# A change to a kernel

A Trainium2 kernel in raw Bass. Each change is traced through the code before it is run; then its result is given, and at the end why.

## The inputs

From the reference program:

~~~python
D_MODEL = 1024
BATCH = 1
SEQ = 256
DEPTH = 1
N_META = 16
ATTN_HEADS = 4
ATTN_HEAD_DIM = 64
ATTN_VALUE_DIM = 2 * ATTN_HEAD_DIM
ATTN_WIDTH = ATTN_HEADS * ATTN_VALUE_DIM
CONV_WIDTH = D_MODEL - ATTN_WIDTH
CONV_K = 3
MIX_WIDTH = ATTN_WIDTH + CONV_WIDTH
IN_PROJ_WIDTH = 3 * ATTN_WIDTH + 3 * CONV_WIDTH
N_EXPERTS = 16
EC_CAPACITY_FACTOR = 2
D_FF_EXPERT = 2 * D_MODEL
ROPE_THETA = 10000.0
Q_BLOCK = 128
NORM_EPS = 1e-6
N_BRANCHES = 4
BRANCH_WIDTH = 512
D_FF = 4 * D_MODEL
DN_HEADS = 4
DN_HEAD_DIM = 128
DN_CONV = 4
DN_CHUNK = 64
MLA_HEADS = 4
MLA_Q_RANK = 256
MLA_KV_RANK = 128
MLA_NOPE = 128
MLA_ROPE = 64
MLA_V = 128
MLA_QK_DIM = MLA_NOPE + MLA_ROPE
SG_GROUPS = 4
SG_GROUP_DIM = 128
SG_CHUNK = 128
FOX_HEADS = 4
FOX_HEAD_DIM = 128
D_IN = sum(IN_SPLITS)
_drawn_inputs = setup_inputs
def setup_inputs(seed=0):
    out = dict(first_inputs(seed))
    for name, value in second_inputs(seed + 1).items():
        if name != "x":
            out[name + "_2"] = value
    return out
def setup_inputs(seed=0):
    import zlib
    import numpy as np
    out = dict(_drawn_inputs(seed))
    spreads = {}
    factors = {'lambda_q1': 8.0,
     'attn_subln_g': 3.729,
     'ffn_norm_g': 3.964,
     'mla_q_norm_g_2': 6.351,
     'mla_kv_norm_g_2': 3.432,
     'mla_qk_q_g_2': 6.075,
     'mla_qk_k_g_2': 6.016,
     'fox_q_norm_g_2': 4.181,
     'fox_k_norm_g_2': 4.613,
     'dn_out_norm_g_2': 3.466,
     'sg_v_norm_g_2': 4.938,
     'sg_b_s_2': 3.411}
    for name, (base, spread) in spreads.items():
        noise = np.random.default_rng([zlib.crc32(name.encode()), seed]).standard_normal(out[name].shape)
        drawn = base * np.exp(spread * noise) if base else spread * noise
        out[name] = __import__('jax').numpy.asarray(drawn.astype(out[name].dtype))
    for name, factor in factors.items():
        out[name] = (out[name] * factor).astype(out[name].dtype)
    return out
~~~

## The kernel

This version passes the check below. Parts that the changes do not touch are left out, as marked.

~~~python
from contextlib import ExitStack
from itertools import cycle
import numpy as np
import concourse.bass as bass
from concourse import mybir
F32 = mybir.dt.float32
F32R = mybir.dt.float32r
I32 = mybir.dt.int32
ALU = mybir.AluOpType
ACT = mybir.ActivationFunctionType
AX = mybir.AxisListType.X
P = 128
D = 1024
L = 272
NM = 16
# ... lines 16 to 18 left out
TT = [(16, 128), (144, 128), (0, 16)]
# ... lines 20 to 32 left out
V_MIXG, V_CONV, V_SUB, V_LAM, V_WR = 0, 8, 20, 21, 277
# ... lines 34 to 79 left out
class Signals:
# ... lines 81 to 89 left out
    def mark(self, name, *event, by=1):
        self.count[name] = self.count.get(name, 0) + by
        if not self.final:
            assert event not in self.value, event
        self.value[event] = (name, self.count[name])
        return self.sem(name), by
    def at(self, *event):
        if not self.final:
            return None, 0
        name, n = self.value[event]
        return self.sem(name), n
    def now(self, name):
        return self.sem(name), self.count.get(name, 0)
# ... lines 103 to 105 left out
    def wait_ge(self, sem, value):
        if sem is not None and self.reached.get(sem.name, 0) < value:
            self.e.wait_ge(sem, value)
            self.reached[sem.name] = value
class Rehearsal:
    def then_inc(self, sem, by):
        return self
# ... lines 113 to 117 left out
    def wait_ge(self, sem, value):
        return self
# ... lines 120 to 125 left out
        before, self.held[bank] = self.held.get(bank), tile
        self.where[tile] = bank
        return before
    def of(self, *tile):
        return self.where.get(tile, 0)
def bc(ap, axis, n):
    a = ap.unsqueeze(axis)
    shape = list(a.shape)
    shape[axis] = n
    return a.broadcast_to(shape)
class Memory:
    def __init__(self, nc):
# ... lines 138 to 141 left out
        self.cst = cst = sb("cst", 0, NCST)
        self.vec = vec = sb("vec", 992, 416)
        self.gbc = sb("gbc", 1408, 1024)
        hx = 2432
        self.H = sb("H", hx, 3072).rearrange("p (t d) -> p t d", t=3)
# ... lines 147 to 152 left out
        self.ident = cst[:, C_ID:C_ID + 128]
# ... lines 154 to 166 left out
        self.ss, self.rs, self.mhalf = small(4), small(4), small(16)
# ... lines 168 to 173 left out
        self.fr = small(16)
# ... lines 175 to 186 left out
        at = [ring0]
# ... lines 188 to 195 left out
        at[0] = ring0 + 2048 * (WH_SLOT + 2)
# ... lines 197 to 208 left out
        at[0] = mix0
        self.qraw, self.t1, self.t2 = take("qraw", 2 * L, 2), take("t1", 2 * L, 2), take("t2", 2 * L, 2)
        at[0] = ar0
        self.XN = take("XN", 3072, 3)
        self.V = sb("V", ar0, 3 * 512).rearrange("p (a b) -> p a b", a=3)
        self.hnT = take("hnT", 8 * L, 8)
        junk0 = at[0]
        self.junk = take("junk", 1024)
        self.hnp = [sb("hnhi", at[0], 8 * L, F32R).rearrange("p (a b) -> p a b", a=8), hnlo]
# ... lines 218 to 223 left out
        at[0] = ar0
# ... lines 225 to 228 left out
        at[0] = ar0 + 6272
# ... lines 230 to 235 left out
        hi = sb("XNhi", xn0, 2048, F32R).rearrange("p (t c) -> p t c", t=2)
        lo = [sb("XNlo0", xn0 + 2048, 1024, F32R), sb("XNlo1", hx + 2048, 1024, F32R)]
        self.XNp = [[hi[:, ti, :] for ti in range(2)], lo]
        at[0] = ring0
# ... lines 240 to 250 left out
        at[0] = raw0 + 1024 * RAW
        KW = take("KW", NK2 + NW2)
        self.KW, self.KT, self.VW = KW, KW[:, 0:NK2], KW[:, NK2:NK2 + NW2]
        at[0] = ring0 + 2048 * WP_SLOT
# ... lines 255 to 316 left out
        at[0] = big0
# ... lines 318 to 324 left out
        at[0] = big0 + 16384 + 4 * 256
        self.rope_q, self.rope_k = take("ropeq", 256, 4, 2), take("ropek", 256, 4, 2)
        self.KR, self.kr_w = take("KR", 128, 2), take("krw", 128, 4)
        self.ZD, self.ZB = take("ZD", 256), take("ZB", 256)
# ... lines 329 to 335 left out
        w, hi, lo = (v.rearrange("p (k c) -> p k c", k=8) for v in (self.ring[i], self.wh[j % 5], self.ring_lo[i]))
# ... lines 337 to 340 left out
        at = (0, 2048, 2048, 0)[i] + m * 256
# ... lines 342 to 356 left out
def pe_program(pe, m, sig, banks):
    e, at, mark = pe.e, sig.at, sig.mark
    PS, ident = m.PS, m.ident
    def room(bank, *tile):
        before = banks.put(bank, *tile)
        if before is not None:
            pe.wait_ge(*at("out", *before))
        return bank
    def idle_run(n, bank, a, b):
# ... lines 366 to 372 stand in the diff
            b = room(2 * ti + half, "hnT1", ti, half)
            pe.wait_ge(*at("xn1", ti))
            for k in range(4):
                c = half * 4 + k
                ins = e.transpose(PS[:, b, k * 128:k * 128 + n], m.XN[0:n, ti, c * 128:c * 128 + 128], ident[0:n, 0:n])
            ins.then_inc(*mark("pe_turn", "in", "hnT1", ti, half))
    def first(j):
        pe.wait_ge(*at("first hi", j))
        pe.wait_ge(*at("first lo", j))
        return m.first_piece(j)[1:]
    def proj(tile, bank, j):
        b = room(bank, *tile)
        hi = m.first_piece(j)[1]
# ... lines 386 to 399 stand in the diff
        pe.wait_ge(*at("out", "kq", n))
        pe.wait_ge(*at("rotm"))
        e.matmul(PS[:, b, 0:L], m.rotm, m.qraw[:, n % 2, :], start=True, stop=True).then_inc(*mark("pe_proj", "in", "rot", n))
    def meta_values():
        c0, n = TT[2]
        b = room(6, "V", 2)
        for i in range(4, 6):
            pe.wait_ge(*at("w", i))
        for k in range(2):
            for g in range(4):
                o = (2 * (g % 2) + k) * 512
                ins = e.matmul(PS[32 * g:32 * g + n, b, :], m.hnT[:, 2 * g + k, c0:c0 + n],
                               m.ring[4 + g // 2][:, o:o + 512], start=(k == 0), stop=(k == 1), tile_position=(0, 32 * g))
        ins.then_inc(*mark("pe_proj", "in", "V", 2))
    def value_piece(p):
        hi, lo = first(8 + p)
        for ti, (c0, n) in enumerate(TT[:2]):
            b = room(6 + ti, "V", ti) if p == 0 else 6 + ti
            for k2 in range(2):
                k = 2 * p + k2
                for q, w in ((0, hi), (1, hi), (0, lo)):
                    ins = e.matmul(PS[:, b, :], m.hnp[q][:, k, c0:c0 + n], w[:, k2, :],
                                   start=(k == 0 and w is hi and q == 0), stop=(k == 7 and w is lo))
            if p == 3:
# ... lines 424 to 430 stand in the diff
    for n in range(8):
        proj(("kq", n), n % 4, n).then_inc(*mark("pe_proj", "in", "kq", n))
        if n == 4:
            meta_values()
        if n > 0:
            rotate(n - 1)
    def scores(u):
        ti, h = divmod(u, 4)
# ... lines 439 to 448 left out
        c0, n = TT[ti]
        for i in range(2):
# ... lines 451 to 455 left out
            e.matmul(PS[0:n, b, 0:L], m.qT[rows, h, c0:c0 + n], m.kT[rows, h, :], start=True, stop=True).then_inc(*mark("pe_attn", "in", "s", u, i))
    def turn_probs(u):
# ... lines 458 to 460 left out
        for kt, (k0, kn) in enumerate(TT):
            ins = e.transpose(PS[0:kn, b, kt * 128:kt * 128 + n], m.Am[0:n, u % 2, k0:k0 + kn], ident[0:n, 0:n])
        ins.then_inc(*mark("pe_attn", "in", "AT", u))
    def values(u):
        ti, h = divmod(u, 4)
        n = TT[ti][1]
# ... lines 467 to 470 left out
        if ti == 2:
            for kt, (k0, kn) in enumerate(TT):
# ... lines 473 to 477 left out
        for kt, (k0, kn) in enumerate(TT):
# ... lines 479 to 481 left out
    def turn_out(ti):
        c0, n = TT[ti]
        b = room(5 if ti < 2 else 4, "oT", ti)
        pe.wait_ge(*at("o normed", ti))
        if ti == 2:
            e.transpose(PS[:, b, 0:128], m.O[:, 2, 0:128], ident).then_inc(*mark("pe_attn", "in", "oT", 2))
            return
        for h in range(4):
            ins = e.transpose(PS[:, b, h * 128:h * 128 + n], m.O[0:n, ti, h * 128:h * 128 + 128], ident[0:n, 0:n])
        ins.then_inc(*mark("pe_attn", "in", "oT", ti))
# ... lines 492 to 499 left out
    for u in range(9):
# ... lines 501 to 506 left out
        if u == 7:
            turn_out(0)
# ... lines 509 to 513 left out
    def out_tile(ti, db, bank):
        c0, n = TT[ti]
        b = room(bank, "wo", ti, db)
        pe.wait_ge(*at("out", "oT", ti))
        for c in range(8):
# ... lines 519 to 523 left out
            ins = e.matmul(PS[0:n, b, :], m.mixT[:, c, c0:c0 + n], w[:, o:o + 512], start=(c == 0), stop=(c == 7))
        ins.then_inc(*mark("pe_out", "in", "wo", ti, db))
    def turn_rows(ti, b0, b1):
        c0, n = TT[ti]
        for half in range(2):
            b = room((b0, b1)[half], "hnT2", ti, half)
            pe.wait_ge(*(at("out", "wo", ti, half) if ti < 2 else at("meta rows")))
            for k in range(4):
                c = half * 4 + k
                ins = e.transpose(PS[:, b, k * 128:k * 128 + n], m.H[0:n, ti, c * 128:c * 128 + 128], ident[0:n, 0:n])
# ... lines 534 to 541 stand in the diff
    for c in range(4):
        for g in range(4):
            ch, db = 4 * (g % 2) + c, g // 2
            w = m.ring[ring_slot(12 + ch // 2)]
            o = (ch % 2) * 1024 + db * 512
            ins = e.matmul(PS[32 * g:32 * g + n, b, :], m.mixT[:, ch, c0:c0 + n], w[:, o:o + 512], start=(c == 0), stop=(c == 3),
# ... lines 548 to 554 left out
    def logits(ti, bank):
        c0, n = TT[ti]
        b = room(bank, "lg", ti)
        pe.wait_ge(*at("router gains"))
        for k in range(8):
            pe.wait_ge(*at("out", "hnT2", ti, k // 4))
            ins = e.matmul(PS[0:n, b, 0:16], m.hnT[:, k, c0:c0 + n], m.wr[:, k, :], start=(k == 0), stop=(k == 7))
# ... lines 562 to 566 left out
    for ti, (c0, n) in enumerate(TT):
        pe.wait_ge(*at("aff", ti))
        ins = e.transpose(PS[0:16, b, c0:c0 + n], m.af[0:n, ti, :], ident[0:n, 0:n])
    ins.then_inc(*mark("pe_out", "in", "affT"))
    b = room(7, "ranksT")
    idle_run(5, 0, ident, m.cst[:, 0:512])
    pe.wait_ge(*at("ranks"))
    for ti, (c0, n) in enumerate(TT[:2]):
        ins = e.transpose(PS[0:n, b, ti * 16:ti * 16 + 16], m.aT[0:16, c0:c0 + n], ident[0:16, 0:16])
    ins.then_inc(*mark("pe_out", "in", "ranksT"))
    misc = cycle((5, 6, 7))
    def gather(c):
        for half in range(2):
            b = room((4, 6)[c % 2] + half, "xg", c, half)
            for ti in range(2):
                pe.wait_ge(*at("xn hi", ti))
                pe.wait_ge(*at("xn lo", ti))
                pe.wait_ge(*at("slots", half, ti))
                for q in range(2):
                    ins = e.matmul(PS[:, b, 0:272], m.XNp[q][ti][:, c * 128:c * 128 + 128], m.S[:, ti, 8 * half:8 * half + 8, :],
                                   start=(ti == 0 and q == 0), stop=(ti == 1 and q == 1))
            ins.then_inc(*mark("pe_moe", "in", "xg", c, half))
# ... lines 589 to 607 left out
    def gates(p):
        b = room(next(misc), "gt", p)
        for ti in range(2):
            pe.wait_ge(*at("gated", p, ti))
            ins = e.transpose(PS[:, b, ti * 128:ti * 128 + 128], m.GA[:, ti, :], ident)
# ... lines 613 to 621 left out
    def turn_hidden(ex):
        for q in range(2):
            b = room(next(misc), "ht", ex, q)
            pe.wait_ge(*at("out", "gu", ex, q, 1))
            for i in range(4):
                ins = e.transpose(PS[:, b, i * 128:i * 128 + 128], m.SL[:, q, i * 128:i * 128 + 128], ident)
# ... lines 628 to 658 left out
    def tile3(b, K, lhs, rhs):
        for k in range(K):
            for q, (p1, p2) in enumerate(PASSES):
# ... lines 662 to 670 left out
    def tile_early(i, bank):
        v = [x.rearrange("p (k c) -> p k c", k=8) for x in piece(P_QKV + i)]
        b = room(bank, "qkv", i)
        for k in range(8):
            pe.wait_ge(*at("early hi", k))
            pe.wait_ge(*at("early lo", k))
            for q, (p1, p2) in enumerate(PASSES):
# ... lines 678 to 680 left out
        hi, lo = (x.rearrange("p (k c) -> p k c", k=8) for x in piece(n))
# ... lines 682 to 699 left out
    for i in range(EARLY):
        tile_early(i, 4 + i % 4).then_inc(*mark("pe_c_proj", "in", "qkv", i))
        if i == 2:
# ... lines 703 to 705 left out
            e.matmul(PS[:, b, 0:256], m.ones, m.ZD, start=True, stop=True).then_inc(*mark("pe_norm", "in", "scales"))
# ... lines 707 to 731 left out
    for ti in range(2):
# ... lines 733 to 756 left out
    for ti in range(2):
        for w, (src, name) in enumerate(((m.N[:, ti, 0:4], "qn"), (m.N[:, ti, 4:8], "kn"), (m.KB[:, ti], "kb"), (m.QD[:, ti], "qd"))):
# ... lines 759 to 762 left out
        for ti in range(2):
# ... lines 764 to 855 left out
    for ti in range(2):
# ... lines 857 to 859 left out
        ti, r0 = c // 2, 64 * (c % 2)
# ... lines 861 to 897 left out
        for ti in range(2):
# ... lines 899 to 908 left out
        for ti in range(2):
# ... lines 910 to 928 left out
        fox, h, ti = UNITS[u]
# ... lines 930 to 944 left out
    def turn_scores(u):
        ti = UNITS[u][2]
        b = room(next(rot), "pt", u)
        pe.wait_ge(*at("probs", u))
        for kt in range(ti + 1):
            ins = e.transpose(PS[:, b, kt * 128:kt * 128 + 128], m.SCs[u % 4][:, kt * 128:kt * 128 + 128], ident)
        ins.then_inc(*mark("pe_attn2", "in", "pt", u))
    def value(u):
        fox, h, ti = UNITS[u]
# ... lines 954 to 995 left out
    def quad(k, last, acts, w, name):
        for db in range(2):
            for ti in range(2):
                b = room(4 + 2 * ti + db, name, ti, db) if k == 0 else 4 + 2 * ti + db
                for q, (p1, p2) in enumerate(PASSES):
# ... lines 1001 to 1011 left out
    for j in range(4):
        b = room(j, "h2", j)
        for k2 in range(2):
            for ti in range(2):
                pe.wait_ge(*at("out", "h2o", ti, j // 2))
                c = 256 * j + 128 * k2
                ins = e.transpose(PS[:, b, 256 * k2 + 128 * ti:256 * k2 + 128 * ti + 128], m.H[:, ti, c:c + 128], ident)
        ins.then_inc(*mark("pe_norm", "in", "h2", j))
    for i in range(32):
        tile_sides(P_FF1 + i, "ff1", i).then_inc(*mark("pe_ff", "in", "ff1", i))
    for i in range(32):
        w = piece(P_FF2 + i)
        pe.wait_ge(*at("ff hi", i))
        pe.wait_ge(*at("ff lo", i))
        quad(i, 31, m.fh, w, "ff2").then_inc(*mark("pe_merge", "in", "ff2", 1, 1) if i == 31 else mark("pe_ff", "ff2 used", i))
# ... lines 1027 to 1036 stand in the diff
    for ti, (c0, n) in enumerate(TT):
        act.wait_ge(*at("x", ti))
        act.wait_ge(*now("act_norm"))
        e.activation(m.junk[0:n, :], H[0:n, ti, :], ACT.Square, accum_out=m.ss[0:n, ti:ti + 1]).then_inc(*mark("act_norm", "ss1", ti))
    def first_hi(j):
        w, hi, lo = m.first_piece(j)
# ... lines 1043 to 1047 left out
        e.copy(hi, w).then_inc(*mark("act_first", "first hi", j))
    def rows_hi(ti):
        c0, n = TT[ti]
        for half in range(2):
            k4 = slice(4 * half, 4 * half + 4)
            act.wait_ge(*at("out", "hnT1", ti, half))
            e.copy(m.hnp[0][:, k4, c0:c0 + n], m.hnT[:, k4, c0:c0 + n]).then_inc(*mark("act_norm", "hn hi", ti, half))
# ... lines 1055 to 1060 left out
    for n in range(8):
# ... lines 1062 to 1068 left out
        if n == 4:
            act.wait_ge(*at("in", "V", 2))
            e.copy(m.V[0:NM, 2, :], PS[96:96 + NM, banks.of("V", 2), :]).then_inc(*mark("act_proj", "V quarter"))
        if n == 3:
            act.wait_ge(*at("angle"))
            e.activation(m.sinN.rearrange("p t c -> p (t c)"), m.rr, ACT.Sin).then_inc(*mark("act_norm", "sin"))
            act.wait_ge(*at("angle cos"))
            e.activation(m.cosN.rearrange("p t c -> p (t c)"), m.kk, ACT.Sin).then_inc(*mark("act_norm", "cos"))
            act.wait_ge(*at("lambda sums"))
            e.activation(m.l3, m.l2, ACT.Exp).then_inc(*mark("act_norm", "lambda exps"))
    for j in range(12, 15):
        first_hi(j)
    def turned_probs(u):
# ... lines 1082 to 1086 left out
        src = PS[:, b, 0:256].rearrange("p (k c) -> p k c", k=2)[:, :, 0:n]
        e.copy(m.AT[:, u % 2, 0:2, 0:n], src).then_inc(*mark("act_attn", "AT half", u))
        e.copy(m.AT[0:NM, u % 2, 2, 0:n], PS[0:NM, b, 256:256 + n]).then_inc(*mark("act_attn", "out", "AT", u))
# ... lines 1090 to 1112 left out
    for ti in range(2):
# ... lines 1114 to 1128 left out
    def square(ti):
        n = TT[ti][1]
        act.wait_ge(*at("in", "conv", 11))
        act.wait_ge(*now("act_out"))
        e.activation(m.junk[0:n, :], H[0:n, ti, :], ACT.Square, accum_out=m.ss[0:n, ti:ti + 1]).then_inc(*mark("act_out", "ss2", ti))
# ... lines 1134 to 1137 left out
    def normed_turned(ti):
        c0, n = TT[ti]
        b = banks.of("hnT2", ti, 0)
        act.wait_ge(*at("in", "hnT2", ti, 0))
        src = PS[:, b, :].rearrange("p (k c) -> p k c", k=4)[:, :, 0:n]
        e.copy(m.hnT[:, 0:4, c0:c0 + n], src).then_inc(*mark("act_out", "out", "hnT2", ti, 0))
# ... lines 1144 to 1151 left out
    for g in range(1, 4):
        e.copy(m.O[0:NM, g - 1, :], PS[32 * g:32 * g + NM, b, :]).then_inc(*mark("act_out", "wo2 quarter", g))
    normed_turned(0)
    act.wait_ge(*at("meta rows"))
# ... lines 1156 to 1161 left out
    for ti in (0, 2, 1):
        c0, n = TT[ti]
# ... lines 1164 to 1171 left out
    e.dma_start(m.gbc, t["gbc"][1]).then_inc(*mark("ld_gbc", "gbc", 1, by=16))
# ... lines 1173 to 1207 left out
    def row_sums(src, c, *event):
        act.wait_ge(*now("act_sums"))
        e.activation(m.JKf, src, ACT.Square, accum_out=c).then_inc(*mark("act_sums", "sums", *event))
    for ti in range(2):
# ... lines 1212 to 1214 left out
    e.dma_start(m.SW, t["sgw"]).then_inc(*mark("ld_sgw", "sgw", by=16))
    for ti in range(2):
        act.wait_ge(*at("hg", ti))
# ... lines 1218 to 1244 left out
        for ti in range(2):
# ... lines 1246 to 1275 left out
    for ti in range(2):
        act.wait_ge(*at("in", "N", ti, 0))
        e.copy(m.N[:, ti, 0:4, :], PS[:, banks.of("N", ti, 0), :].rearrange("p (g c) -> p g c", g=4)).then_inc(*mark("act_gdn", "out", "N", ti, 0))
    for ti in range(2):
# ... lines 1280 to 1289 left out
    def sums(parts, c, *event):
        for g, v in enumerate(parts):
# ... lines 1292 to 1294 left out
            e.activation(m.JK[:, g % 4, 0:v.shape[1]], v, ACT.Square, accum_out=c[:, g:g + 1]).then_inc(*mark("act_sums", *said))
    for ti in range(2):
# ... lines 1297 to 1304 left out
    e.activation(m.JK[:, 0, 0:1], m.eg[:, 0:1], ACT.Gelu_apprx_tanh).then_inc(*mark("act_sums", "table"))
# ... lines 1306 to 1308 left out
    for ti in range(2):
# ... lines 1310 to 1313 left out
    for ti in range(2):
# ... lines 1315 to 1322 left out
    for ti in range(2):
# ... lines 1324 to 1411 left out
        for ti in range(2):
# ... lines 1413 to 1419 left out
        for ti in range(2):
# ... lines 1421 to 1442 left out
        fox, h, ti = UNITS[u]
# ... lines 1444 to 1479 left out
    for ti in range(2):
# ... lines 1481 to 1508 left out
    for k in range(8):
        act.wait_ge(*at("in", "h2", k // 2))
        act.wait_ge(*at("in", "h2o", 1, 1))
        e.mul(m.hT[0][:, k, :], PS[:, banks.of("h2", k // 2), 256 * (k % 2):256 * (k % 2) + 256],
              m.vec[:, V_N2 + k:V_N2 + k + 1]).then_inc(*mark("act_norm2", "h2 hi", k))
# ... lines 1514 to 1516 left out
    for i in range(32):
# ... lines 1518 to 1524 left out
        if i in (4, 6):
            ti = i // 2 - 2
            row_sums(H[:, ti, :], m.fr[:, 8 + ti:9 + ti], "h2", ti)
# ... lines 1528 to 1530 left out
    for db in range(2):
        for ti in range(2):
            act.wait_ge(*at("out", "ff2", ti, db))
            e.dma_start(t["out"][:, ti, db * 512:db * 512 + 512], H[:, ti, db * 512:db * 512 + 512]).then_inc(*mark("st_out", "stored", ti, db, by=16))
# ... lines 1535 to 1554 left out
    if n < P_FF2:
        return "in", "ff1", n - P_FF1
    return "ff2 used", n - P_FF2
def dve_program(dve, m, sig, banks, t):
    e, at, mark, now = dve.e, sig.at, sig.mark, sig.now
    PS, H = m.PS, m.H
# ... lines 1561 to 1590 stand in the diff
    e.tensor_copy(m.posf, m.posi).then_inc(*mark("dve_norm", "posf"))
    dve.wait_ge(*now("dve_norm"))
    e.tensor_tensor(ang.rearrange("p (t c) -> p t c", t=2), bc(m.posf, 2, 32), bc(m.invf, 1, 2), ALU.mult).then_inc(*mark("dve_norm", "ang"))
    dve.wait_ge(*now("dve_norm"))
    e.tensor_scalar(kk, ang, 1.0 / TWO_PI, 12582912.0, ALU.mult, ALU.add).then_inc(*mark("dve_norm", "turns raw"))
    dve.wait_ge(*now("dve_norm"))
    e.tensor_scalar(kk, kk, -12582912.0, None, ALU.add).then_inc(*mark("dve_norm", "turns"))
    for i, (c, src) in enumerate(((C1, ang), (C2, rr), (C3, rr))):
        dve.wait_ge(*now("dve_norm"))
        e.scalar_tensor_tensor(rr, kk, -c, src, ALU.mult, ALU.add).then_inc(*mark("dve_norm", "less turns", i))
    dve.wait_ge(*now("dve_norm"))
    e.tensor_scalar(rr, rr, 3.1415925, -3.1415925, ALU.min, ALU.max).then_inc(*mark("dve_norm", "angle"))
    dve.wait_ge(*now("dve_norm"))
    e.tensor_scalar(kk, rr, TWO_PI / 4, TWO_PI / 2, ALU.add, ALU.is_gt).then_inc(*mark("dve_norm", "over"))
    dve.wait_ge(*now("dve_norm"))
    e.scalar_tensor_tensor(kk, kk, -TWO_PI, rr, ALU.mult, ALU.add).then_inc(*mark("dve_norm", "wrapped"))
    dve.wait_ge(*now("dve_norm"))
    e.tensor_scalar(kk, kk, TWO_PI / 4, 3.1415925, ALU.add, ALU.min).then_inc(*mark("dve_norm", "quarter on"))
    dve.wait_ge(*now("dve_norm"))
    e.tensor_scalar(kk, kk, -3.1415925, None, ALU.max).then_inc(*mark("dve_norm", "angle cos"))
    dve.wait_ge(*at("vec"))
    e.tensor_tensor(m.wr, m.wr, bc(m.cst[:, C_FG:C_FG + 8], 2, 16), ALU.mult).then_inc(*mark("dve_norm", "router gains"))
    e.tensor_tensor(m.g1, m.cst[:, C_GF:C_GF + 8], m.cst[:, C_N1:C_N1 + 8], ALU.mult).then_inc(*mark("dve_norm", "gains"))
    vl = m.vec[:, V_LAM:V_LAM + 256].rearrange("p (i a d) -> p i a d", i=2, a=2)
    lt = m.lt.rearrange("p (i d) -> p i d", i=2)
    e.tensor_tensor(lt, vl[:, :, 0, :], vl[:, :, 1, :], ALU.mult).then_inc(*mark("dve_norm", "lambda products"))
    dve.wait_ge(*now("dve_norm"))
    e.tensor_reduce(m.l2, lt, AX, ALU.add).then_inc(*mark("dve_norm", "lambda sums"))
    def values_sum():
        dve.wait_ge(*at("V quarter"))
        dve.wait_ge(*at("in", "V", 2))
        for g in range(3):
            event = ("out", "V", 2) if g == 2 else ("V sum", g)
            dve.wait_ge(*now("dve_attn"))
            e.tensor_tensor(m.V[0:NM, 2, :], m.V[0:NM, 2, :], PS[32 * g:32 * g + NM, banks.of("V", 2), :], ALU.add).then_inc(*mark("dve_attn", *event))
# ... lines 1626 to 1639 left out
    for n in range(8):
# ... lines 1641 to 1643 left out
        first_lo(n + 4)
    first_lo(12)
# ... lines 1646 to 1649 left out
    first_lo(13)
    def softmax(u):
# ... lines 1652 to 1657 left out
        if u == 0:
            first_lo(14)
        elif u < 8:
            first_lo(16 + u)
# ... lines 1662 to 1669 left out
        e.tensor_scalar(m.Am[0:n, j, :], m.Pm[0:n, j, 1, :], rowl[:, 1:2], None, ALU.mult).then_inc(*mark("dve_attn", "A half", u))
        dve.wait_ge(*now("dve_attn"))
        e.scalar_tensor_tensor(m.Am[0:n, j, :], m.Pm[0:n, j, 0, :], rowr[:, 0:1], m.Am[0:n, j, :], ALU.mult, ALU.add).then_inc(*mark("dve_attn", "A", u))
    def conv(i):
        mo, part = divmod(i, 3)
        j = mo % 2
        def cw(k):
            return m.vec[:, V_CONV + 3 * mo + k:V_CONV + 3 * mo + k + 1]
        src = PS[:, banks.of("conv", i), 0:L]
# ... lines 1679 to 1704 left out
    def out_normed(ti):
        dve.wait_ge(*at("o power", ti))
# ... lines 1707 to 1712 left out
        e.tensor_tensor(o3, o3, bc(sr, 2, 128), ALU.mult).then_inc(*mark("dve_attn", "o normed", ti))
    def out_turned(ti):
        c0, n = TT[ti]
        dve.wait_ge(*at("in", "oT", ti))
        src = PS[:, banks.of("oT", ti), 0:512 if ti < 2 else 128].rearrange("p (h c) -> p h c", h=4)[:, :, 0:n]
        e.tensor_scalar(m.mixT[:, 0:4, c0:c0 + n], src,
                        m.vec[:, V_SUB:V_SUB + 1], 0.8, ALU.mult, ALU.mult).then_inc(*mark("dve_attn", "out", "oT", ti))
    for u in range(9):
        softmax(u)
        if u == 0:
            first_lo(15)
            first_lo(16)
# ... lines 1725 to 1729 left out
        elif u == 7:
            out_turned(0)
# ... lines 1732 to 1736 left out
    out_turned(1)
    out_sums(2)
    out_normed(2)
    def mean(ti):
        n = TT[ti][1]
        dve.wait_ge(*at("ss2", ti))
        e.tensor_scalar(m.rs[0:n, ti:ti + 1], m.ss[0:n, ti:ti + 1], 1.0 / D, EPS, ALU.mult, ALU.add).then_inc(*mark("dve_out", "ms2", ti))
    def normed(ti):
        n = TT[ti][1]
# ... lines 1746 to 1748 left out
        e.scalar_tensor_tensor(m.XN[0:n, ti, :], H[0:n, ti, :], rs, m.gbc[0:n, :], ALU.mult, ALU.mult).then_inc(*mark("dve_out", "xn2", ti))
# ... lines 1750 to 1752 left out
    def normed_turned(ti):
        c0, n = TT[ti]
        dve.wait_ge(*at("in", "hnT2", ti, 1))
        src = PS[:, banks.of("hnT2", ti, 1), :].rearrange("p (k c) -> p k c", k=4)[:, :, 0:n]
        e.tensor_copy(m.hnT[:, 4:8, c0:c0 + n], src).then_inc(*mark("dve_out", "out", "hnT2", ti, 1))
    def residual(ti, db):
# ... lines 1759 to 1767 stand in the diff
    b = banks.of("wo2")
    dve.wait_ge(*at("in", "wo2"))
    h0, h1 = H[0:NM, 2, 0:512], H[0:NM, 2, 512:1024]
    dve.wait_ge(*at("wo2 quarter", 3))
    e.tensor_tensor(h0, h0, PS[0:NM, b, :], ALU.add).then_inc(*mark("dve_out", "out", "wo2"))
    e.tensor_tensor(h1, h1, m.O[0:NM, 1, :], ALU.add).then_inc(*mark("dve_out", "meta part"))
    dve.wait_ge(*now("dve_out"))
    e.tensor_tensor(h0, h0, m.O[0:NM, 0, :], ALU.add).then_inc(*mark("dve_out", "meta half"))
    e.tensor_tensor(h1, h1, m.O[0:NM, 2, :], ALU.add).then_inc(*mark("dve_out", "meta rows"))
    normed_turned(0)
    mean(2)
# ... lines 1779 to 1781 left out
    mean(1)
    normed_turned(1)
    normed(1)
    for ti in (0, 2, 1):
        n = TT[ti][1]
# ... lines 1787 to 1792 left out
    for ti in (0, 2, 1):
        n = TT[ti][1]
# ... lines 1795 to 1822 left out
    for half in range(2):
        e0, e1 = 8 * half, 8 * half + 8
        for ti in range(2):
            e.tensor_tensor(m.S[:, ti, e0:e1, :], bc(m.iota[:, 0:CAP], 1, 8), bc(m.ps[:, ti, e0:e1], 2, CAP), ALU.is_equal).then_inc(*mark("dve_route", "slots", half, ti))
# ... lines 1827 to 1833 left out
    def scattered(p):
        for db in range(2):
            for ti in range(2):
                hv = H[:, ti, db * 512:db * 512 + 512]
# ... lines 1838 to 1843 left out
    for ex in range(NE):
# ... lines 1845 to 1849 left out
        if ex % 2 == 0:
            if ex >= 2:
                scattered(p - 1)
            for ti in range(2):
                if p > 0:
                    dve.wait_ge(*at("in", "gt", p - 1))
                e.tensor_tensor(m.GA[:, ti, :].rearrange("p (e s) -> p e s", e=2)[:, :, 0:CAP], m.S[:, ti, 2 * p:2 * p + 2, :].bitcast(F32),
                                bc(m.af[:, ti, 2 * p:2 * p + 2], 2, CAP), ALU.mult).then_inc(*mark("dve_moe", "gated", p, ti))
# ... lines 1858 to 1870 left out
        src, g = turned(k)
# ... lines 1872 to 1875 left out
    for ti in range(2):
        e.tensor_tensor(m.XB[:, ti, :], H[:, ti, :], m.gbc, ALU.mult).then_inc(*mark("dve_norm2", "hg", ti))
    for ti in range(2):
        x = m.fr[:, ti:ti + 1]
        dve.wait_ge(*at("sums", "h", ti))
        e.tensor_scalar(x, x, 1.0 / D, EPS, ALU.mult, ALU.add).then_inc(*mark("dve_norm2", "mean h", ti))
# ... lines 1882 to 1895 stand in the diff
    lo(4)
    dve.wait_ge(*at("in", "scales"))
    e.tensor_copy(m.ZB, PS[:, banks.of("scales"), 0:256]).then_inc(*mark("dve_norm2", "out", "scales"))
    dve.wait_ge(*now("dve_norm2"))
    for k in range(8):
        src, g = turned(k)
        event = ("out", "h1", k // 2) if k % 2 else ("h1 half", k)
# ... lines 1903 to 1924 left out
    def mean_of(c, mean, *event):
        dve.wait_ge(*at("sums", *event))
        e.tensor_scalar(c, c, mean, EPS, ALU.mult, ALU.add).then_inc(*mark("dve_side", "mean", *event))
    spx, spa, beta = m.spx, m.spa, m.beta
    for ti in range(2):
        dve.wait_ge(*at("out", "nat", 0, ti))
    e.tensor_tensor(spx[:, :, 0:4], m.MS[:, :, 448:452], bc(m.VW[:, W_DT:W_DT + 4], 1, 2), ALU.add).then_inc(*mark("dve_gdn", "sp dt"))
    e.tensor_tensor(spx[:, :, 4:8], m.MS[:, :, 456:460], bc(m.VW[:, W_FB:W_FB + 4], 1, 2), ALU.add).then_inc(*mark("dve_gdn", "sp fb"))
# ... lines 1933 to 1942 left out
    e.scalar_tensor_tensor(m.g8, spa[:, :, 0:4], -1.0, bc(m.ea, 1, 2), ALU.mult, ALU.mult).then_inc(*mark("dve_gdn", "g8"))
# ... lines 1944 to 1949 left out
    e.tensor_tensor(m.RB, bc(tric, 1, 8), bc(g8f, 2, 128), ALU.mult).then_inc(*mark("dve_gdn", "RB"))
# ... lines 1951 to 1955 left out
    for ti in range(2):
# ... lines 1957 to 1972 left out
    def scaled(dst, src, c, W, *event):
        e.tensor_tensor(dst, src, bc(c, 2, W), ALU.mult).then_inc(*mark("dve_gdn", *event))
    for ti in range(2):
# ... lines 1976 to 1978 left out
        dve.wait_ge(*at("power", "n8", ti))
        e.tensor_scalar(c[:, 0:4], c[:, 0:4], 128.0 ** -0.5, None, ALU.mult).then_inc(*mark("dve_gdn", "q power", ti))
# ... lines 1981 to 1991 left out
    e.tensor_tensor(m.DT, m.DT, bc(tric, 1, 8), ALU.mult).then_inc(*mark("dve_gdn", "DT"))
    for ti in range(2):
# ... lines 1994 to 1999 left out
        for ti in range(2):
# ... lines 2001 to 2004 left out
    def latent_norm(ti):
        parts = (("cq", 0, 256, 1.0 / 256), ("ckv", 256, 384, 1.0 / 128), ("kr", 384, 448, None))
        for name, a, z, mean in parts[:2]:
            v = m.MS[:, ti, a:z]
            dve.wait_ge(*at("power", name, ti))
# ... lines 2010 to 2020 left out
    def sg_norm(ti):
        c = m.c4["sg", ti]
        mean_of(c, 1.0 / 128, "sg", ti)
        dve.wait_ge(*at("power", "sg", ti))
# ... lines 2025 to 2036 left out
    def fox_norm(ti, q):
# ... lines 2038 to 2041 left out
        dve.wait_ge(*at("power", name, ti))
        e.tensor_tensor(v4, v4, bc(c, 2, 128), ALU.mult).then_inc(*mark("dve_side", "fox normed", ti, q))
# ... lines 2044 to 2092 left out
    for q in range(2):
        dve.wait_ge(*at("in", "X0", q))
        e.tensor_tensor(m.X[:, 4 * q:4 * q + 4, :], bc(m.ident, 1, 4), PS[:, banks.of("X0", q), :].rearrange("p (r c) -> p r c", r=4), ALU.subtract).then_inc(*mark("dve_gdn", "out", "X0", q))
    dve.wait_ge(*at("level", 0))
    e.tensor_tensor(m.XT, bc(m.ident, 1, 8), m.M[0], ALU.subtract).then_inc(*mark("dve_gdn", "XT 0"))
    dve.wait_ge(*at("sgw"))
    e.tensor_tensor(m.SW, m.SW, bc(tri, 1, 4), ALU.mult).then_inc(*mark("dve_gdn", "SW"))
# ... lines 2100 to 2122 left out
    for c in range(4):
        ti, r0 = c // 2, 64 * (c % 2)
# ... lines 2125 to 2136 left out
        if c < 3:
# ... lines 2138 to 2140 left out
            e.tensor_tensor(m.SD, m.STs[c % 2], bc(m.egl[:, o:o + 4], 2, 128), ALU.mult).then_inc(*mark("dve_gdn", "faded", c))
# ... lines 2142 to 2147 left out
    def row_start(h):
# ... lines 2149 to 2153 left out
        e.tensor_scalar(m.R0, m.KT[:, K_TRI:K_TRI + 256], m.lf[:, 0, h:h + 1], None, ALU.mult).then_inc(*mark("dve_attn2", "rows half", h))
# ... lines 2155 to 2157 left out
        for ti in range(2):
# ... lines 2159 to 2162 left out
    def on_norm(ti):
        v, c = m.ON[:, ti], m.c4["on", ti]
        mean_of(c, 1.0 / 128, "on", ti)
        dve.wait_ge(*at("power", "on", ti))
# ... lines 2167 to 2184 left out
        fox, h, ti = UNITS[u]
# ... lines 2186 to 2203 left out
    def query_norm(ti):
        dve.wait_ge(*at("power", "q", ti))
        e.tensor_scalar(m.c4["q", ti], m.c4["q", ti], 192.0 ** -0.5, None, ALU.mult).then_inc(*mark("dve_side", "q scale", ti))
    def key_power(ti):
# ... lines 2208 to 2211 left out
        e.tensor_scalar(c, c, 1.0 / 192, EPS, ALU.mult, ALU.add).then_inc(*mark("dve_side", "mean", "k", ti))
    def key_norm(ti):
        c = m.c4["k", ti]
        dve.wait_ge(*at("power", "k", ti))
        e.tensor_tensor(m.MK[:, ti], m.MK[:, ti], bc(c, 2, 128), ALU.mult).then_inc(*mark("dve_side", "k scaled", ti))
        dve.wait_ge(*at("k rotated", ti))
        e.tensor_tensor(m.MR[:, ti], bc(m.KR[:, ti, :], 1, 4), bc(c, 2, 64), ALU.mult).then_inc(*mark("dve_side", "kr scaled", ti))
    for u in range(16):
# ... lines 2220 to 2236 left out
        elif u in (9, 12):
            ti = u // 3 - 3
            e.scalar_tensor_tensor(H[:, ti, :], H[:, ti, :], m.fr[:, ti:ti + 1], m.gbc, ALU.mult, ALU.mult).then_inc(*mark("dve_norm2", "residual", ti))
# ... lines 2240 to 2245 left out
        hi, lo_ = (m.BH[:, q, i % 2, :] if i > 0 else m.B0[:, q, :] for q in range(2))
# ... lines 2247 to 2279 left out
    for db in range(2):
        for ti in range(2):
            hv = H[:, ti, db * 512:db * 512 + 512]
# ... lines 2283 to 2285 left out
    for k in range(8):
# ... lines 2287 to 2289 left out
        e.scalar_tensor_tensor(m.hT[1][:, k, :], PS[:, banks.of("h2", j), 256 * (k % 2):256 * (k % 2) + 256], m.vec[:, V_N2 + k:V_N2 + k + 1],
# ... lines 2291 to 2295 left out
    for i in range(32):
# ... lines 2297 to 2304 left out
        if i in (8, 10):
            r = m.fr[:, 4 + i // 2:5 + i // 2]
            dve.wait_ge(*at("sums", "h2", i // 2 - 4))
            e.tensor_scalar(r, r, 1.0 / D, EPS, ALU.mult, ALU.add).then_inc(*mark("dve_norm2", "mean h2", i // 2 - 4))
# ... lines 2309 to 2313 left out
    for db in range(2):
        for ti in range(2):
            hv = H[:, ti, db * 512:db * 512 + 512]
            dve.wait_ge(*at("in", "ff2", ti, db))
            dve.wait_ge(*at("h2 scale", ti))
            e.scalar_tensor_tensor(hv, PS[:, banks.of("ff2", ti, db), :], m.fr[:, 8 + ti:9 + ti], hv, ALU.mult, ALU.add).then_inc(*mark("dve_ff", "out", "ff2", ti, db))
def pool_program(pool, m, sig, banks, t):
    e, at, mark, now = pool.e, sig.at, sig.mark, sig.now
    mhalf, KT, VW = m.mhalf, m.KT, m.VW
    pool.wait_ge(*at("mhalf"))
    for ti, (c0, n) in enumerate(TT):
# ... lines 2325 to 2327 left out
        e.tensor_tensor(rs, rs, mhalf[0:n, 0:1], ALU.pow).then_inc(*mark("pool_first", "rs1", ti))
# ... lines 2329 to 2337 left out
    for ti, (c0, n) in enumerate(TT):
# ... lines 2339 to 2347 left out
        e.tensor_tensor(sr, sr, mhalf[:, 0:H_], ALU.pow).then_inc(*mark("pool_first", "o power", ti))
    for ti in (0, 2, 1):
        c0, n = TT[ti]
# ... lines 2351 to 2353 left out
        e.tensor_tensor(rs, rs, mhalf[0:n, 0:1], ALU.pow).then_inc(*mark("pool_first", "rs2", ti))
    pool.wait_ge(*at("max8", 0))
    pool.wait_ge(*at("xn hi", 1))
    e.tensor_tensor(m.XNp[1][1], m.XN[:, 1, :], m.XNp[0][1].bitcast(F32), ALU.subtract).then_inc(*mark("pool_first", "xn lo", 1))
    pool.wait_ge(*now("pool_first"))
    for n in range(3):
        pool.wait_ge(*at("hi", n))
        e.tensor_tensor(m.wp_lo[n], m.raw[n], m.wp_hi[n].bitcast(F32), ALU.subtract).then_inc(*mark("pool_norm", "lo", n))
# ... lines 2362 to 2372 stand in the diff
        cb = m.cb[:, i, 3:259]
        e.tensor_tensor(cb, cb, m.ZB, ALU.mult).then_inc(*mark("pool_conv", "conv2 scaled", i))
    pool.wait_ge(*now("pool_norm"))
    def power(c, G, *event):
        pool.wait_ge(*at("mean", *event))
        pool.wait_ge(*now("pool_side"))
        e.tensor_tensor(c, c, mhalf[:, 0:G], ALU.pow).then_inc(*mark("pool_side", "power", *event))
    pool.wait_ge(*at("cos"))
    pool.wait_ge(*at("kw2"))
    for name, table, o in (("q", m.rope_q, W_QG + 128), ("k", m.rope_k, W_KG + 128)):
        g1, g2 = (bc(VW[:, o + 32 * i:o + 32 * i + 32], 1, 2) for i in range(2))
        for i, (a, g) in enumerate(((m.cosN, g1), (m.sinN, g2), (m.cosN, g2), (m.sinN, g1))):
            e.tensor_tensor(table[:, i], a, g, ALU.mult).then_inc(*mark("pool_side", "table", name, i))
    for ti in range(2):
        power(m.n8[ti], 8, "n8", ti)
    def turned(out, x, table, w, *event):
        x1, x2 = x[..., 0:32], x[..., 32:64]
        for i, (a, t_) in enumerate(zip((x1, x2, x2, x1), table)):
# ... lines 2391 to 2393 left out
        e.tensor_tensor(out[..., 0:32], w[0], w[1], ALU.subtract).then_inc(*mark("pool_side", "turned first", *event))
        e.tensor_tensor(out[..., 32:64], w[2], w[3], ALU.add).then_inc(*mark("pool_side", *event))
    for ti in range(2):
        pool.wait_ge(*at("out", "nat", 0, ti))
        turned(m.KR[:, ti, :], m.MS[:, ti, 384:448], [m.rope_k[:, i, ti, :] for i in range(4)], [m.kr_w[:, i, :] for i in range(4)], "k rotated", ti)
    def level_mask(n):
        pool.wait_ge(*now("pool_side"))
        mask = KT[:, K_LEV + 128 * n:K_LEV + 128 * n + 128]
        e.tensor_tensor(m.M[n % 2], m.LT, bc(mask, 1, 8), ALU.mult).then_inc(*mark("pool_side", "level", n))
    for ti in range(2):
# ... lines 2404 to 2406 left out
    for n in range(1, 6):
# ... lines 2408 to 2414 left out
        if n == 1:
            for ti in range(2):
                power(m.c1["cq", ti], 1, "cq", ti)
                power(m.c1["ckv", ti], 1, "ckv", ti)
        elif n == 2:
            for ti in range(2):
                power(m.c4["sg", ti], 4, "sg", ti)
        elif n == 3:
            power(m.c4["fq", 0], 4, "fq", 0)
        elif n == 4:
            power(m.c4["fq", 1], 4, "fq", 1)
        else:
            power(m.c4["fk", 0], 4, "fk", 0)
    power(m.c4["fk", 1], 4, "fk", 1)
    for ti in range(2):
        power(m.c4["on", ti], 4, "on", ti)
    def queries_turned(ti):
# ... lines 2432 to 2434 left out
        turned(x, x, [bc(m.rope_q[:, i, ti, :], 1, 4) for i in range(4)], m.rope_w, "q rotated", ti)
    for ti in range(2):
        power(m.c4["q", ti], 4, "q", ti)
        queries_turned(ti)
        power(m.c4["k", ti], 4, "k", ti)
    n = 0
    for i in range(1, 4):
        for mo in range(8):
            pool.wait_ge(*at("out", "br", i, mo))
            pool.wait_ge(*now("pool_merge"))
            e.tensor_tensor(m.MT[:, mo, :], m.MT[:, mo, :], m.TM[:, n % 2, :], ALU.add).then_inc(*mark("pool_merge", "MT", i, mo))
# ... lines 2446 to 2451 stand in the diff
        if i < 4:
            return "in", "kq", 2 * i + 1
        if i < 6:
            return ("V part", 1) if i == 4 else ("in", "V", 1)
        if i < 12:
# ... lines 2457 to 2460 left out
    def freed(i):
# ... lines 2462 to 2476 left out
        return [("in", "wo", 1, 1), ("meta rows",)]
    def fetch(i, src):
# ... lines 2479 to 2482 left out
        elif i == 1:
            sp.wait_ge(*at("ident"))
            sp.wait_ge(*at("vec"))
# ... lines 2486 to 2489 left out
        e.dma_start(m.ring[s], src).then_inc(*mark(f"ring{s}", "w", i, by=16))
    def fetch_four(i, src):
        for j in range(4):
            if brought(i + j) == i + j:
# ... lines 2494 to 2498 left out
                e.dma_start(m.ring_four[s // 4][:, o:o + 2048 * n], src[:, o:o + 2048 * n]).then_inc(*mark(f"ring{s}", "w", i + j, by=16))
# ... lines 2500 to 2509 left out
    def fetch_raw(r, src, freed):
# ... lines 2511 to 2514 left out
        e.dma_start(m.raw[r % RAW][:, 0:src.shape[1]], src).then_inc(*mark(f"raw{r % RAW}", "raw", r, by=16))
        done[r] = freed
    for n in range(P_END):
# ... lines 2518 to 2523 left out
        if n == 2:
            sp.wait_ge(*at("used", last_of(RAW_SLOT + 1)))
            sp.wait_ge(*at("used", last_of(RAW_SLOT + 2)))
            e.dma_start(m.KW, t["kw2"]).then_inc(*mark("ld_kw2", "kw2", by=16))
# ... lines 2528 to 2531 left out
        m.PS = ctx.enter_context(nc.psum_tensor("PS", [P, 8, 512], F32))
        sig = Signals(lambda name: ctx.enter_context(nc.semaphore(name)))
        banks = Banks()
# ... lines 2535 to 2573 left out
def layout(i):
    a = {}
    a["x"] = np.ascontiguousarray(i["x"][0].reshape(2, 128, D).transpose(1, 0, 2))
    a["meta"] = np.ascontiguousarray(i["meta_tokens"])
    a["cst"] = constants()
    a["cst"][:, C_GF:C_GF + 8] = col(i["final_norm_g"])
    a["cst"][:, C_N1:C_N1 + 8] = col(i["norm1_g_2"][0])
    a["cst"][:, C_FG:C_FG + 8] = col(i["ffn_norm_g"][0])
# ... lines 2582 to 2589 left out
    v = np.zeros((P, NVEC), np.float32)
    v[:, V_MIXG:V_MIXG + 8] = col(i["mix_norm_g"][0])
# ... lines 2592 to 2596 left out
    for j, n in enumerate(("lambda_q1", "lambda_k1", "lambda_q2", "lambda_k2")):
# ... lines 2598 to 2649 left out
~~~

## The check

Each version is built for the chip and then run in the instruction-level simulator with its race detector on. The run must end, and the outputs must be finite and agree with the reference within bounds. A version can fail by a data race, a semaphore race, a deadlock, NaN or inf, wrong values, a read of memory that it has not written, or a refusal by the build. The simulator fills memory that was never written with NaN and refuses most reads of bytes that still belong to an earlier tile.

## Change 1, to the kernel above

~~~diff
--- before.py
+++ after.py
@@ -366,7 +366,7 @@
         for _ in range(n):
             e.matmul(PS[:, bank, 0:b.shape[1]], a, b, start=True, stop=True)
     pe.wait_ge(*at("zeros"))
-    idle_run(13, 7, m.ZD[:, 0:128], m.ZD)
+    idle_run(9, 7, m.ZD[:, 0:128], m.ZD)
     pe.wait_ge(*at("ident"))
     for ti, (c0, n) in enumerate(TT):
         for half in range(2):
@@ -386,14 +386,14 @@
         pe.wait_ge(*at("first hi", j))
         for k in range(8):
             e.matmul(PS[:, b, 0:L], hi[:, k, :], m.hnp[0][:, k, :], start=(k == 0), stop=False)
-        hi, lo = first(j)
-        for k in range(8):
-            e.matmul(PS[:, b, 0:L], lo[:, k, :], m.hnp[0][:, k, :], start=False, stop=False)
         for ti in range(3):
             for half in range(2):
                 pe.wait_ge(*at("hn lo", ti, half))
         for k in range(8):
-            ins = e.matmul(PS[:, b, 0:L], hi[:, k, :], m.hnp[1][:, k, :], start=False, stop=(k == 7))
+            e.matmul(PS[:, b, 0:L], hi[:, k, :], m.hnp[1][:, k, :], start=False, stop=False)
+        hi, lo = first(j)
+        for k in range(8):
+            ins = e.matmul(PS[:, b, 0:L], lo[:, k, :], m.hnp[0][:, k, :], start=False, stop=(k == 7))
         return ins
     def rotate(n):
         b = room(4 + n % 2, "rot", n)
@@ -424,7 +424,7 @@
                 ins.then_inc(*mark("pe_proj", "in", "V", ti))
         if p < 3:
             ins.then_inc(*mark("pe_proj", "V part", p))
-    idle_run(4, 7, ident, m.cst[:, 0:256])
+    idle_run(3, 7, ident, m.cst[:, 0:256])
     for ti in range(3):
         for half in range(2):
             pe.wait_ge(*at("hn hi", ti, half))
@@ -534,8 +534,8 @@
             ins.then_inc(*mark("pe_out", "in", "hnT2", ti, half))
     out_tile(0, 0, 0)
     turn_out(1)
+    turn_out(2)
     out_tile(0, 1, 1)
-    turn_out(2)
     c0, n = TT[2]
     b = room(5, "wo2")
     pe.wait_ge(*at("out", "oT", 2))
@@ -1027,10 +1027,10 @@
 def act_program(act, m, sig, banks, t):
     e, at, mark, now = act.e, sig.at, sig.mark, sig.now
     PS, H = m.PS, m.H
-    e.dma_start(H[:, 0, :], t["x"][:, 0, :]).then_inc(*mark("ld_x0", "x", 0, by=16))
-    e.dma_start(H[:, 1, :], t["x"][:, 1, :]).then_inc(*mark("ld_x1", "x", 1, by=16))
+    e.dma_start(H[0:NM, 2, :], t["meta"]).then_inc(*mark("ld_x2", "x", 2, by=16))
     e.dma_start(m.cst[:, 0:256], t["cst"][:, 0:256]).then_inc(*mark("ld_ident", "ident", by=16))
-    e.dma_start(H[0:NM, 2, :], t["meta"]).then_inc(*mark("ld_x2", "x", 2, by=16))
+    act.wait_ge(*at("zeros"))
+    e.activation(m.junk[:, 0:8], m.ZD[:, 0:8], ACT.Square).then_inc(*mark("act_norm", "table load"))
     e.dma_start(m.vec[:, 0:NVEC], t["vec"]).then_inc(*mark("ld_vec", "vec", by=16))
     e.dma_start(m.cst[:, 256:], t["cst"][:, 256:]).then_inc(*mark("ld_cst", "rotm", by=16))
     e.dma_start(m.gbc, t["gbc"][0]).then_inc(*mark("ld_gbc", "gbc", 0, by=16))
@@ -1561,30 +1561,34 @@
     mhalf, kk, rr, ang = m.mhalf, m.kk, m.rr, m.ang
     e.memset(m.ZD, 0.0).then_inc(*mark("dve_zeros", "zeros"))
     e.memset(mhalf, -0.5).then_inc(*mark("dve_norm", "mhalf"))
+    def rows_turned(ti):
+        c0, n = TT[ti]
+        dve.wait_ge(*at("vec"))
+        for half in range(2):
+            dve.wait_ge(*at("in", "hnT1", ti, half))
+            src = PS[:, banks.of("hnT1", ti, half), :].rearrange("p (k c) -> p k c", k=4)[:, :, 0:n]
+            g = bc(m.vec[:, V_MIXG + half * 4:V_MIXG + half * 4 + 4], 2, n)
+            e.tensor_tensor(m.hnT[:, half * 4:half * 4 + 4, c0:c0 + n], src, g, ALU.mult).then_inc(*mark("dve_norm", "out", "hnT1", ti, half))
     for ti, (c0, n) in enumerate(TT):
         rs = m.rs[0:n, ti:ti + 1]
         dve.wait_ge(*at("ss1", ti))
         e.tensor_scalar(rs, m.ss[0:n, ti:ti + 1], 1.0 / D, EPS, ALU.mult, ALU.add).then_inc(*mark("dve_norm", "ms1", ti))
         dve.wait_ge(*at("rs1", ti))
         e.tensor_scalar(m.XN[0:n, ti, :], H[0:n, ti, :], rs, None, ALU.mult).then_inc(*mark("dve_norm", "xn1", ti))
-    dve.wait_ge(*at("vec"))
-    for ti, (c0, n) in enumerate(TT):
-        for half in range(2):
-            dve.wait_ge(*at("in", "hnT1", ti, half))
-            src = PS[:, banks.of("hnT1", ti, half), :].rearrange("p (k c) -> p k c", k=4)[:, :, 0:n]
-            g = bc(m.vec[:, V_MIXG + half * 4:V_MIXG + half * 4 + 4], 2, n)
-            e.tensor_tensor(m.hnT[:, half * 4:half * 4 + 4, c0:c0 + n], src, g, ALU.mult).then_inc(*mark("dve_norm", "out", "hnT1", ti, half))
+        if ti == 1:
+            rows_turned(0)
+    rows_turned(1)
+    rows_turned(2)
     def first_lo(j):
         w, hi, lo = m.first_piece(j)
         dve.wait_ge(*at("first hi", j))
         e.tensor_tensor(lo, w, hi.bitcast(F32), ALU.subtract).then_inc(*mark("dve_first", "first lo", j))
-    first_lo(0)
     for ti, (c0, n) in enumerate(TT):
         for half in range(2):
             hn, hi, lo = (v[:, half * 4:half * 4 + 4, c0:c0 + n] for v in (m.hnT, *m.hnp))
             dve.wait_ge(*at("hn hi", ti, half))
             e.tensor_tensor(lo, hn, hi.bitcast(F32), ALU.subtract).then_inc(*mark("dve_norm", "hn lo", ti, half))
-    for j in range(1, 4):
+    for j in range(4):
         first_lo(j)
     dve.wait_ge(*at("invf"))
     dve.wait_ge(*at("rotm"))
@@ -1759,9 +1763,9 @@
         hv = H[:, ti, db * 512:db * 512 + 512]
         dve.wait_ge(*at("in", "wo", ti, db))
         e.tensor_tensor(hv, hv, PS[:, banks.of("wo", ti, db), :], ALU.add).then_inc(*mark("dve_out", "out", "wo", ti, db))
+    out_turned(2)
     residual(0, 0)
     residual(0, 1)
-    out_turned(2)
     mean(0)
     normed(0)
     normed_lo(0)
@@ -1882,14 +1886,14 @@
     lo(3)
     for ti in range(2):
         x, y, z = m.fr[:, ti:ti + 1], m.fr[:, 2 + ti:3 + ti], m.fr[:, 4 + ti:5 + ti]
-        dve.wait_ge(*at("power h", ti))
+        dve.wait_ge(*at("powers h"))
         dve.wait_ge(*at("sums", "hg", ti))
         e.scalar_tensor_tensor(z, y, 1.0 / D, x, ALU.mult, ALU.mult).then_inc(*mark("dve_norm2", "mean hg", ti))
         dve.wait_ge(*now("dve_norm2"))
         e.tensor_scalar(z, z, x, EPS, ALU.mult, ALU.add).then_inc(*mark("dve_norm2", "mean hg eps", ti))
     for ti in range(2):
         x, z = m.fr[:, ti:ti + 1], m.fr[:, 4 + ti:5 + ti]
-        dve.wait_ge(*at("power hg", ti))
+        dve.wait_ge(*at("powers hg"))
         e.tensor_scalar(z, z, x, None, ALU.mult).then_inc(*mark("dve_norm2", "h1 scale", ti))
         dve.wait_ge(*now("dve_norm2"))
         e.tensor_scalar(m.ZD[:, 128 * ti:128 * ti + 128], m.ident, z, None, ALU.mult).then_inc(*mark("dve_norm2", "diagonal", ti))
@@ -2362,11 +2366,11 @@
     pool.wait_ge(*at("in", "sc", 7, 1, 1))
     e.memset(m.cb[:, :, 0:3], 0.0).then_inc(*mark("pool_norm", "cb zero"))
     for name, o in (("h", 0), ("hg", 4)):
+        x = m.fr[:, o:o + 2]
         for ti in range(2):
-            x = m.fr[:, o + ti:o + ti + 1]
-            pool.wait_ge(*at("mean " + name if o == 0 else "mean hg eps", ti))
-            pool.wait_ge(*now("pool_norm"))
-            e.tensor_tensor(x, x, mhalf[:, 0:1], ALU.pow).then_inc(*mark("pool_norm", "power " + name, ti))
+            pool.wait_ge(*at("mean h" if o == 0 else "mean hg eps", ti))
+        pool.wait_ge(*now("pool_norm"))
+        e.tensor_tensor(x, x, mhalf[:, 0:2], ALU.pow).then_inc(*mark("pool_norm", "powers " + name))
     pool.wait_ge(*at("out", "scales"))
     for i in range(EARLY):
         pool.wait_ge(*at("out", "qkv", i))
@@ -2446,6 +2450,8 @@
             n += 1
 def sp_program(sp, m, sig, banks, t):
     e, at, mark = sp.e, sig.at, sig.mark
+    e.dma_start(m.H[:, 0, :], t["x"][:, 0, :]).then_inc(*mark("ld_x0", "x", 0, by=16))
+    e.dma_start(m.H[:, 1, :], t["x"][:, 1, :]).then_inc(*mark("ld_x1", "x", 1, by=16))
     e.dma_start(m.posi, t["pos"]).then_inc(*mark("ld_pos", "positions", by=16))
     e.dma_start(m.invf, t["kw2"][:, K_INV:K_INV + 32]).then_inc(*mark("ld_pos", "invf", by=16))
     def used(i):
~~~

### Trace

1. The hunks, in order.
- PE: first `idle_run` 13 → 9 matmuls, bank 7.
- PE `proj`: the `hi × hnp[1]` pass now precedes `first(j)` and the `lo × hnp[0]` pass; `stop` and the returned `ins` move to the latter.
- PE: second `idle_run` 4 → 3.
- PE: `turn_out(2)` (bank 4) before `out_tile(0, 1, 1)` (bank 1).
- ACT: the `x` loads leave; `meta` goes first; new Square from `m.ZD[:, 0:8]` to `m.junk[:, 0:8]`, one more increment on `act_norm`.
- DVE: `rows_turned(0)` inside the norm loop at `ti == 1`; `first_lo(0)` after the six "hn lo".
- DVE: `out_turned(2)` before both residuals.
- DVE: waits renamed "powers h", "powers hg".
- POOL: four `pow` on one column become two on `m.fr[:, o:o + 2]`.
- SP: the two `x` loads, on `ld_x0`, `ld_x1`.

2. Idle runs. Each matmul has `start=True, stop=True` and carries no mark, so no semaphore value depends on the counts.

3. `proj`, accumulation. Before: hi·hnp0, lo·hnp0, hi·hnp1. After: hi·hnp0, hi·hnp1, lo·hnp0. Still 24 matmuls into `PS[:, b, 0:272]`, `start` only at k = 0 of the first pass. The Trainium skill, "PSUM — Partial Sum Buffer", says a matmul without the first flag adds where the written-bit is set and that matmuls complete in program order. The sum changes only in fp32 rounding, and the mark on the last matmul covers all 24. `hnp[1]` is read behind the six "hn lo" waits, `lo` behind `pe.wait_ge(*at("first lo", j))` inside `first(j)`. Both guards moved with their reads.

4. Can `first_lo(0)` now close a cycle? DVE order: hn lo ×6, then first lo 0, 1, 2, 3. `dve_first` counts are 1..4 as before. "hn lo" waits for "hn hi" from ACT `rows_hi`, which waits for "out hnT1" from `rows_turned`, all earlier on DVE. A cycle needs ACT to wait on "first lo 0" ahead of a `rows_hi`. The waits of `first_hi` (1043–1047) and the call order (1055–1060) are left out. The printed index `m.wh[j % 5]` gives pieces 0..4 separate buffers, so reuse starts at j = 5. PE needs "hn lo" first and "first lo 0" second, the order DVE now produces. No cycle shows in print.

5. `rows_turned(0)` at `ti == 1`. DVE: ms1 0, xn1 0, ms1 1, xn1 1, turned(0), ms1 2, xn1 2, turned(1), turned(2). Turned(0) waits on "in hnT1 0 half", which needs "zeros", "ident" and "xn1" 0 only. Banks are `2 * ti + half` = 0, 1 / 2, 3 / 4, 5, none previously held, so `room` adds no wait. It also waits on "vec", which ACT issues before its Square loop after waiting only on "zeros", DVE's first instruction. POOL's "rs1" 2 follows "ms1" 2, later but not circular. `XN` (3072 words from `ar0`) and `hnT` are consecutive `take`s, so writing `hnT[:, :, 16:144]` does not touch `XN[0:16, 2, :]`. DVE reads bank 0 while PE writes 1, 2 or 3, and bank 1 while PE writes 2 or 3: different banks. `V` aliases `XN`, but is written from n = 4 of the projections on. Marks are looked up by event, so the shifted `dve_norm` counts follow.

6. New ACT Square. Input: `m.ZD` is written by `e.memset(m.ZD, 0.0)` under that name and read behind `act.wait_ge(*at("zeros"))`. SBUF fp32 in and out, legal for ScalarE, result 0. Next write of `junk`: the loop has `act.wait_ge(*now("act_norm"))` before each Square. Values: ti = 0 waits ≥ 1 (formerly ≥ 0, skipped), then increments to 2; ti = 1 waits ≥ 2; ti = 2 waits ≥ 3, ends at 4. The write-after-write on `junk[:, 0:8]` is ordered by the first of these.

7. Is the read of `ZD` ordered before its later overwrite ("diagonal")? DVE waits on "ss1" 0, value 2 on `act_norm`, whose instruction itself waited for value 1. DVE's diagonal comes after that wait. Do `ZD` or `junk` bytes belong to a load in flight? Their absolute offsets are left out; the only earlier accesses are loads into `H`, `cst`, `vec`, `gbc` below `hx + 3072`, and ring fetches, while `junk` lies after `hnT` in the `ar0` area. No overlap is printed.

8. Loads. `x` 0, `x` 1 and `meta` each keep their own semaphore, one DMA of 16 each, so no two share a count. SP and ACT are both hardware descriptor queues for plain copies. ACT waits on `at("x", ti)`; DVE's read of `H` in "xn1" follows "ss1", which followed that wait. The resolution of `at` is by the rehearsal pass, independent of which program marks the event. The Trainium skill, "DMA: Bandwidth & Descriptors", says completion is not first-in-first-out per issuing engine. The printed consumers use "ident", "vec", "rotm" by name.

9. `turn_out(2)` earlier. PE: wo(0,0) bank 0, oT 1 bank 5, oT 2 bank 4, wo(0,1) bank 1, wo2 bank 5. DVE: `out_turned(1)`, `out_sums(2)`, `out_normed(2)`, `out_turned(2)`, residual(0,0), residual(0,1). "o normed" 2 comes from DVE before any residual and needs "o power" 2 from POOL, which precedes the "rs2" loop. So PE's wait does not depend on wo(0,1). `out_turned(2)` needs "in oT 2", which needs the holder of bank 4 released; the order of `room` calls per bank is unchanged, and `out_tile(0, 1, 1)` touches bank 1 only. That holder is an attention-phase tile, since no out-phase tile took bank 4 earlier. No cycle.

10. Did the residuals order anything for `out_turned(2)`? It writes `mixT[:, 0:4, 0:16]`; `out_tile(0, ·)` reads columns 16:144, disjoint. The reader of 0:16 waits `at("out", "oT", 2)`. Could the bytes alias something the wait on "in wo 0 1" used to cover? The new wait "in oT 2" still follows all PE attention work and wo(0,0), and PE had waited for "o normed" 2. The removed coverage is only wo(0,1), which reads `mixT` and the ring. It closes. `dve_attn` counts keep their order; `dve_out` counts are unchanged.

11. POOL powers. "h": `fr[:, 0:2]`, both columns written by "mean h" 0, 1, both waited. "hg": `fr[:, 4:6]`, waits on "mean hg eps" 0 and 1. DVE emits both eps marks in its first loop, which waits only on "powers h", sums and DVE's own `now("dve_norm2")`; "powers hg" is waited in the second loop. No cycle. `mhalf` is `small(16)`, fully memset to −0.5, so `[:, 0:2]` is written and matches `x` in shape. DVE reads of x, z come after the power and column writes ("h1 scale") after "powers hg". A remaining use of "power h" in a left-out line would fail in `at` at build; the printed uses are all renamed, and the `power` helper uses the separate event `"power", ...`. `pool_norm` gains two increments fewer, and its printed waits use `now` or events.

12. Weighing. No fault follows from the printed lines. The riskiest new access is the Square writing `junk[:, 0:8]` ahead of the first row sums, closed by `act.wait_ge(*now("act_norm"))`; next is the earlier `out_turned(2)`, closed by `dve.wait_ge(*at("in", "oT", ti))`. Residual risk lies in unprinted aliasing and ACT waits. The version is expected to pass.

Verdict before the run: it passes the check (chance of passing: 88 in 100).

### Result

The version passed the check.

## Why change 1 passed

A near version was refused by the build:

~~~text
AssertionError: ('table',)
  line 2652, in kernel: program(nc, t)
  line 2542, in program: act_program(Lane(Rehearsal()), m, sig, banks, t)
  line 1305, in act_program: e.activation(m.JK[:, 0, 0:1], m.eg[:, 0:1], ACT.Gelu_apprx_tanh).then_inc(*mark("act_sums", "table"))
  line 93, in mark: assert event not in self.value, event
~~~

From that version to this one:

~~~diff
--- before.py
+++ after.py
@@ -1031,5 +1031,5 @@
     e.dma_start(m.cst[:, 0:256], t["cst"][:, 0:256]).then_inc(*mark("ld_ident", "ident", by=16))
     act.wait_ge(*at("zeros"))
-    e.activation(m.junk[:, 0:8], m.ZD[:, 0:8], ACT.Square).then_inc(*mark("act_norm", "table"))
+    e.activation(m.junk[:, 0:8], m.ZD[:, 0:8], ACT.Square).then_inc(*mark("act_norm", "table load"))
     e.dma_start(m.vec[:, 0:NVEC], t["vec"]).then_inc(*mark("ld_vec", "vec", by=16))
     e.dma_start(m.cst[:, 256:], t["cst"][:, 256:]).then_inc(*mark("ld_cst", "rotm", by=16))
~~~

Two places could most easily have broken, both in the new ScalarE Square.

Its data: it reads `m.ZD[:, 0:8]` behind `act.wait_ge(*at("zeros"))`. It writes `m.junk[:, 0:8]`, which the first row-sum Square overwrites behind `act.wait_ge(*now("act_norm"))`, now a wait for 1.

Its event name: the deciding rule comes from the kernel's code. `mark` stores `self.value[event] = (name, self.count[name])`, keyed by the event alone, not by the semaphore, and in the rehearsal asserts `event not in self.value`. So an event name must be unique across all semaphores. The near version marked the Square `mark("act_norm", "table")`. Later in `act_program` the Gelu line marks `mark("act_sums", "table")`, the same key `('table',)` on another semaphore, and the assertion fired there, as the message shows. That Gelu line also stands in the passing kernel, where it is the only holder of the key because the Square uses `"table load"`. The refusal gave no program, so nothing reached a chip.

The reorderings hold because each read kept its guard: `hnp[1]` behind the six "hn lo" waits, `lo` behind "first lo" in `first(j)`, `out_turned(2)` behind "in oT", and the two-column `pow` behind both "mean h" or both "mean hg eps" waits.

The trace in hindsight. Steps 3, 6, 9 and 11 decided it, closing the moved reads, the `junk` overwrite and the possible cycles. One clause of step 7 is false: its list of "the only earlier accesses" omits the printed SP loads into `m.posi` and `m.invf`, whose offsets are left out; the pass shows that they did no harm in the simulator. The trace never tested the new names "table load", "powers h" and "powers hg" against `assert event not in self.value`, although the colliding `mark("act_sums", "table")` is printed; step 11 checked only `at` lookups and the `"power"` helper. Step 4 rested on left-out ACT waits, step 7 on left-out offsets, steps 9 and 10 on the unprinted holder of bank 4 and unprinted aliasing of `mixT`. The pass settles these for the simulator: no cycle, no race, no stale "power h" lookup. A chip run: not run.

To carry over. When a change adds or renames a marked event in a kernel whose signal table is keyed by event name alone, search every engine's program for that name, whatever semaphore it is marked on. Then check that the new instruction's input and the next write to its output each stand behind a wait.
